# A change to a kernel

A Trainium2 kernel in raw Bass. Each change is traced through the code before it is run; then its result is given, and at the end why.

## The inputs

From the reference program:

~~~python
D_MODEL = 1024
BATCH = 1
SEQ = 128
DEPTH = 2
DEC_BATCH = 1
DEC_SEQ = 256
PAST_LEN = 128
GRID_W = 64
N_MIXERS = 2
N_HYENA_LAYERS = (DEPTH + 1) // 2
N_ATTN_LAYERS = DEPTH // 2
SHORT_CONV = 3
FILTER_HIDDEN = 64
N_BANDS = 16
POS_EMB_DIM = 1 + 2 * N_BANDS
DECAY_TARGET = 1e-2
FAST_DECAY_PCT = 0.3
SLOW_DECAY_PCT = 1.5
N_HEADS = 16
HEAD_DIM = D_MODEL // N_HEADS
WIN_ROWS = 8
WIN_COLS = 16
Q_BLOCK = 128
N_GROUPS = 4
EXPERTS_PER_GROUP = 4
N_EXPERTS = N_GROUPS * EXPERTS_PER_GROUP
TOP_K = 2
D_EXPERT = 512
DEEPNORM_ALPHA = (2 * DEPTH) ** 0.25
DEEPNORM_BETA = (8 * DEPTH) ** -0.25
LN_EPS = 1e-5
kernel_name = 'hybrid_hyena_natten_hmoe_diffusion_step'
~~~

The reference program's inputs, by name, type and shape:

~~~text
x_prompt: float32 [1, 128, 1024]
x_sample: float32 [1, 256, 1024]
cache_k: float32 [1, 1, 16, 128, 64]
cache_v: float32 [1, 1, 16, 128, 64]
c: float32 [1, 1024]
c_ctx: float32 [1024]
w_ada: float32 [2, 1024, 6144]
b_ada: float32 [2, 6144]
ln_g: float32 [2, 2, 1024]
ln_b: float32 [2, 2, 1024]
hy_w_in: float32 [1, 1024, 3072]
hy_b_in: float32 [1, 3072]
hy_conv_w: float32 [1, 3, 3072]
hy_conv_b: float32 [1, 3072]
hy_f_w1: float32 [1, 33, 64]
hy_f_b1: float32 [1, 64]
hy_f_w2: float32 [1, 64, 64]
hy_f_b2: float32 [1, 64]
hy_f_w3: float32 [1, 64, 2048]
hy_f_freq: float32 [1, 64]
hy_decay: float32 [1, 2048]
hy_d: float32 [1, 1024]
hy_w_out: float32 [1, 1024, 1024]
hy_b_out: float32 [1, 1024]
na_w_qkv: float32 [1, 1024, 3072]
na_b_qkv: float32 [1, 3072]
na_rpb: float32 [1, 16, 15, 31]
na_w_out: float32 [1, 1024, 1024]
na_b_out: float32 [1, 1024]
moe_w_group: float32 [2, 1024, 4]
moe_b_group: float32 [2, 4]
moe_w_expert: float32 [2, 1024, 16]
moe_b_expert: float32 [2, 16]
moe_w_up: float32 [2, 16, 1024, 1024]
moe_w_down: float32 [2, 16, 512, 1024]
~~~

## The kernel

This version passes the check below. Parts that the changes do not touch are left out, as marked.

~~~python
import itertools
import math
from contextlib import ExitStack
import numpy as np
import concourse.bass as bass
from concourse import mybir
D = 1024
KT = D // 128
PROMPT, SAMPLE = 128, 256
TOK = PROMPT + SAMPLE
TT = TOK // 128
COND = [0, 1, 1]
DEPTH = 2
# ... lines 14 to 17 left out
EXPERTS, GROUPS, PER_GROUP = 16, 4, 4
FE = 512
SLOT_TOK = 32
MAX_NB = TOK // SLOT_TOK
TERMS, Y_STEPS = 3, 6
MAX_BLOCKS = 2 * TOK // SLOT_TOK + EXPERTS
# ... lines 24 to 28 left out
TOKENS_AT = [slice(1, 1 + PROMPT), *(slice(PROMPT + 2 + k, PROMPT + 2 + k + 255, 2) for k in range(2))]
# ... lines 30 to 36 left out
DOTS = [[4, 5, 6, 7, 8, 10], [4, 5, 6, 7, 8, 9, 10, 11]]
# ... lines 38 to 45 left out
def place_weights():
    free, held, last, loads = list(range(RING)), [], {}, {}
    for name in LOAD_ORDER:
        n = PIECES.get(name, 1)
        W_AT[name] = len(W_SLOT)
        if name.startswith("moe"):
# ... lines 52 to 69 left out
def ending(l):
    return [(f"out{l}_00", 1), (f"out{l}_01", 1), (f"out{l}_10", 1), (f"xf{l}_0", 2), (f"out{l}_11", 1), (f"logit{l}_0", 1), (f"tok{l}_0", 2),
            (f"out{l}_20", 1), (f"xf{l}_1", 2), (f"out{l}_21", 1), (f"logit{l}_1", 1), (f"tok{l}_1", 2),
            (f"gf{l}", 1), (f"xf{l}_2", 2), (f"logit{l}_2", 1), (f"tok{l}_2", 2), (f"rank{l}", 1)]
# ... lines 74 to 103 left out
V_BIN, V_CW, V_CB = 128, 152, 224
V_LNG, V_LNB = 248, 280
V_COLS = 312
# ... lines 107 to 116 stand in the diff
NO_ROW = 65536
MC_COLS = MC_BLOCK + 1
FIRST = 4
FIRST_USUAL = 2 * FIRST
NB_CUM, NB_ALL, NB_ID, NB_COLS = EXPERTS, 2 * EXPERTS, 2 * EXPERTS + 1, 3 * EXPERTS + 1
def shape_constants():
    def tables(L):
        w = 2 * np.pi * (np.arange(L) + 0.5) / (2 * L)
        a = np.outer(np.arange(L), w)
# ... lines 126 to 128 left out
    by_parity = np.concatenate([np.arange(0, SAMPLE, 2), np.arange(1, SAMPLE, 2)])
    mirrored = np.concatenate([np.arange(128), SAMPLE - 1 - np.arange(128)])
# ... lines 131 to 135 left out
    for L in (PROMPT, SAMPLE):
        pos = np.arange(L, dtype=np.float32)[by_parity if L == SAMPLE else slice(None), None]
# ... lines 138 to 145 left out
    cols[:, 3:6] = 1.0
    cols[0, 3] = cols[0, 4] = 0.0
    moe = np.zeros((128, MC_COLS), np.float32)
# ... lines 149 to 155 stand in the diff
    moe[:, MC_BLOCK] = np.arange(128) // SLOT_TOK + NO_ROW
    return {"k_dft": dft, "k_moe": moe}, feat, cols
def side_by_side(A, feat, cols):
# ... lines 159 to 169 left out
    rows = {f"k_ada{l}": np.ascontiguousarray(A["w_ada"][l][:, 512 * DOTS[l][0]:512 * DOTS[l][-1] + 512].T) for l in range(DEPTH)}
    rows = {n: in_pieces(r, 4) for n, r in rows.items()}
    conds = np.concatenate([A["c_ctx"].reshape(-1), A["c"].reshape(-1)])
    return {"k_first": np.ascontiguousarray(first, np.float32), "k_mlp": mlp, "k_cond": np.ascontiguousarray(conds, np.float32), **rows}
# ... lines 174 to 183 left out
def neighbour_bias(rpb):
    col = np.arange(GRID_W)
    start = np.clip(col - WIN_COLS // 2, 0, GRID_W - WIN_COLS)
    band = (col[None] >= start[:, None]) & (col[None] < start[:, None] + WIN_COLS)
    row = np.arange(ROWS)
# ... lines 189 to 195 left out
def build(nc, A, y_prompt, y_sample, new_k, new_v):
    f32, i32, b16 = mybir.dt.float32, mybir.dt.int32, mybir.dt.bfloat16
# ... lines 198 to 201 left out
    with ctx:
        origin = (nc.sbuf_base + 31) // 32 * 32
        def at(name, shape, offset, dt=f32):
            return nc.alloc_sbuf_tensor_at(name, shape, dt, offset=origin + offset)
        RA = RING * 16384
        RX0 = RA + 12288 + 12384
        RTOK = RX0 + 12384
        RK = RTOK + 12288
        RM = RK + 24576
# ... lines 211 to 228 left out
        oh_tok = at("oh_tok", [128, 2, TT, SLOT_TOK], RK + 3072)
        in_weight = at("in_weight", [128, 2 * TT, LIST], RK + 3840)
# ... lines 231 to 235 left out
        tok = at("tok", [128, TT, D], RTOK)
# ... lines 237 to 252 left out
        rows = at("rows", [128, 2, D], RK)
# ... lines 254 to 277 left out
        mc = at("mc", [128, MC_COLS], RM + 4416)
        nbase = at("nbase", [128, 2 * EXPERTS], RM + 2752)
# ... lines 280 to 285 left out
        NBi = at("NBi", [128, NB_COLS], RM + 3296, i32)
        idxf = at("idxf", [128, 2, TT], RM + 4096)
        pos = at("pos", [128, TT, 16], RM + 4160)
        wk = at("wk", [128, 2, TT], RM + 4352)
        xgT = at("xgT", [128, KT, SLOT_TOK], RM + 5888)
        group_row = [at(f"group_row{b}", [128, 256], RK + 6144 + 1024 * b) for b in range(2)]
        sa = at("sa", [128, 128], RM + 7936)
        he = at("he", [128, 128], RM + 8448)
        heT = at("heT", [128, 128], RM + 8960)
# ... lines 295 to 301 stand in the diff
        list_f = at("list_f", [128, LIST], RM + 15552)
        eye_alpha = at("eye_alpha", [128, 128], RM + 14848)
        oh2 = at("oh2", [128, 2, TT, SLOT_TOK], RM + 12416)
        pick_group = at("pick_group", [128, 2 * TT], RM + 13184)
        pick_slot = at("pick_slot", [128, 2 * TT], RM + 13248)
        in_group = at("in_group", [128, 2 * TT, LIST], RM + 13312)
# ... lines 308 to 332 left out
        ps = [ctx.enter_context(nc.psum_tensor(f"bank{i}", [128, 512], f32)) for i in range(8)]
# ... lines 334 to 356 left out
        ex_ready, ex_done, M_ready, nb_ready, idx_ready = (
            sem(n) for n in ("ex_ready", "ex_done", "M_ready", "nb_ready", "idx_ready"))
# ... lines 359 to 366 left out
            sem(n) for n in ("spread_ready", "spread_evac", "wk_ready", "acc_ready", "eye_ready", "eps_ready"))
        y_out, tile2_scaled, tile2_done = sem("y_out"), sem("tile2_scaled"), sem("tile2_done")
        token_rows = [nc.dram_tensor(f"token_rows{l}", [4 * TOK, D // 4], f32).ap() for l in range(DEPTH)]
# ... lines 370 to 376 stand in the diff
            return (total >> 1) * 2 + 1
        def bank_at(t, o):
            return ps[2 + o][:, 256 * t:256 * t + 256] if t < 2 else ps[6 + o // 2][:, 256 * (o % 2):256 * (o % 2) + 256]
        def bank_spans(t):
            if t < 2:
                return [(bank_at(t, o), slice(256 * o, 256 * o + 256)) for o in range(4)]
            return [(ps[6 + h][:, :], slice(512 * h, 512 * h + 512)) for h in range(2)]
# ... lines 384 to 401 left out
        def _(sp):
# ... lines 403 to 416 left out
            def count_groups(l, e):
                groups = sp.value_load(NBi[0:1, NB_CUM + 1 + e:NB_CUM + 2 + e], min_val=1, max_val=MAX_BLOCKS)
                groups_through[l][e] = whole_pairs(groups) if e == EXPERTS - 1 else groups
            def piece_used(l, i):
# ... lines 421 to 425 left out
                else:
                    sp.wait_ge(moe_sems[l]["up_ready"], groups_through[l][e])
            def wait_slot_free(i):
                j = W_PREV[i]
                if j is None:
                    return
                for l in range(DEPTH):
                    m = W_AT[f"moe{l}"]
# ... lines 434 to 454 left out
            def experts(l):
                up, down = A["k_up"][l], A["k_down"][l]
                first = W_AT[f"moe{l}"]
# ... lines 458 to 460 left out
                for i in range(MOE_W):
                    e, c = divmod(i, 3)
                    if i == RING + EXTRA:
                        sp.wait_ge(nb_ready, l + 1)
# ... lines 465 to 486 left out
                    elif slot == RING:
                        sp.wait_ge(group_ready, G_AT[f"tok{l}_2"] + 2)
                        sp.wait_ge(ln_done, TT * (2 * l + 1))
                        sp.wait_ge(S["rows_sent"], 1)
                    elif slot == RING + 3:
                        sp.wait_ge(S["rows_stored"], 48)
                        sp.wait_ge(S["gathered"], 1)
                    elif slot == RING + 4:
                        sp.wait_ge(S["x_added"], 1)
# ... lines 496 to 499 left out
            def rows_after_experts(l):
                piece_used(l, max(i for i in range(MOE_W) if W_SLOT[W_AT[f"moe{l}"] + i] == RING + 2))
                for src, r in ((A["ln_g"][l, 1], 1), (A["ln_b"][l, 1], 2)):
                    sp.dma_start(rows_moe[:, r, :], bass.AP(src.tensor, src.offset, [[0, 128], [1, D]])).then_inc(rows_moe_in, 16)
# ... lines 504 to 530 left out
            sp.dma_start(dabs[0:1, :], bass.AP(A["hy_decay"].tensor, A["hy_decay"].offset, [[0, 1], [1, 2 * D]])).then_inc(dabs_in, 16)
# ... lines 532 to 539 left out
            for name in LOAD_ORDER[LOAD_ORDER.index("in_0"):LOAD_ORDER.index("out0")]:
                load_named(name)
                if name == "in_0":
                    sp.dma_start(dft[:], A["k_dft"]).then_inc(dft_in, 16)
                    sp.wait_ge(group_ready, G_AT["decay3"] + 1)
                    sp.dma_start(skip[0:1, :], bass.AP(A["hy_d"].tensor, A["hy_d"].offset, [[D, 1], [1, D]])).then_inc(skip_in, 16)
# ... lines 546 to 556 left out
            for h in range(2):
                hs = slice(h * 512, (h + 1) * 512)
                sp.wait_ge(tile2_done, h + 1)
                sp.dma_start(y_sample[0, 128:256, hs], x[:, 2, hs]).then_inc(y_out, 16)
            for h in range(2):
                hs = slice(h * 512, (h + 1) * 512)
                sp.wait_ge(ln_done, 3 * TT + 1 + h)
                sp.dma_start(y_prompt[0, :, hs], x[:, 0, hs]).then_inc(y_out, 16)
            for h in range(2):
                hs = slice(h * 512, (h + 1) * 512)
# ... lines 567 to 570 left out
        def _(pool):
            def row_to_all(dst, src, n):
                return pool.dma_start(dst, bass.AP(src.tensor, src.offset, [[0, 128], [1, n]]))
# ... lines 574 to 585 left out
            def mirrored(r):
                hs = slice(0, 512)
# ... lines 588 to 592 left out
            for n in range(5):
                h, q = divmod(n, 3)
                hs = slice(h * 512, (h + 1) * 512)
# ... lines 596 to 602 left out
            def load_rows(l, bias):
                row_to_all(rows[:, 0, :], bias, D).then_inc(bv_in, 16)
                row_to_all(rows[:, 1, :], A["ln_g"][l, 0], D).then_inc(rows_in, 16)
            def load_beta(l):
                row_to_all(row_beta[:], A["ln_b"][l, 0], D).then_inc(rows_in, 16)
            def moe_side(l):
# ... lines 609 to 613 left out
                pool.dma_start(mc[:], A["k_moe"]).then_inc(moe_in, 16)
                pool.wait_ge(var_ready, TT * (2 * l + 1))
                nc.gpsimd.memset(yt[:], 0.0).then_inc(S["yt_ready"], 1)
                nc.gpsimd.memset(ohT[:], 0.0).then_inc(S["ohT_ready"], 1)
                for t in range(TT):
                    for h in range(2):
                        wait_evacuated(pool, G_AT[f"tok{l}_{t}"] + h)
                    pool.dma_start(token_rows[l][512 * t:512 * t + 512, :].rearrange("(p j) n -> p (j n)", j=4), tok[:, t, :]
                                   ).then_inc(S["rows_stored"], 16)
                nc.gpsimd.memset(spare[:], 0.0).then_inc(S["rows_sent"], 1)
                picked = idxf[:].rearrange("p k t -> p (k t)")
                hots, hots_tok = (a[:].rearrange("p k t s -> p (k t) s") for a in (oh2, oh_tok))
                picks_step = itertools.count(1)
                def picks_link(ins):
                    ins.then_inc(S["picks_step"], 1)
                    pool.wait_ge(S["picks_step"], next(picks_step))
# ... lines 630 to 632 left out
                pool.wait_ge(S["oh_ready"], 1)
                picks_link(g.tensor_scalar(pick_group[:], picked, 1.0 / SLOT_TOK, 0.5 / SLOT_TOK - 0.5, ALU.mult, ALU.add))
                picks_link(g.tensor_scalar_add(pick_group[:], pick_group[:], whole))
                picks_link(g.tensor_scalar_add(pick_group[:], pick_group[:], -whole))
                picks_link(g.tensor_scalar(pick_slot[:], pick_group[:], -float(SLOT_TOK), None, ALU.mult))
                g.tensor_tensor(pick_slot[:], pick_slot[:], picked, ALU.add).then_inc(S["picks_ready"], 1)
# ... lines 639 to 646 stand in the diff
                    nc.gpsimd.tensor_tensor(spare[:], cols[:, 0:1], cols[:, 0:1], ALU.mult)
                    nc.gpsimd.indirect_dma_start(
                        out=group_row[b][:, :], out_offset=None, in_=token_rows[l][:, :],
# ... lines 650 to 666 stand in the diff
            moe_side(0)
            pool.wait_ge(acc_ready, 1)
            row_to_all(bv[:], A["na_b_qkv"][:, 2 * D:3 * D], D).then_inc(bv_in, 16)
# ... lines 670 to 686 left out
            for h in range(2):
                hs = slice(h * 512, (h + 1) * 512)
# ... lines 689 to 693 left out
        def _(pe):
# ... lines 695 to 704 left out
            def mm(out, lhsT, rhs, first=True, last=True):
                return nc.tensor.matmul(out, lhsT, rhs, start=first, stop=last)
            def keep_busy(free_bank, n):
                for _ in range(n):
                    mm(free_bank[:, 0:128], ident[:], ident[:])
            def cond_rows_of(k):
# ... lines 711 to 715 left out
                for j in range(KT):
                    q = slice(32 * (j % 4), 32 * (j % 4) + 32)
                    last = mm(out[q, :], scond[:, j, :], w[:, j, :], j < 4, j >= 4)
                last.then_inc(group_ready, 1)
            def cond_sum_of(k):
# ... lines 721 to 723 left out
                for f in range(4):
                    last = mm(out[:, 2 * f:2 * f + 2], arow_at[l][:, n0 % 2, f * 128:(f + 1) * 128], cond_sum[:])
                last.then_inc(group_ready, 1)
            def gates(name, l, first_col, conds=(0, 1)):
                for c in conds:
                    for h in range(2):
                        g = G_AT[name] + 2 * (c - conds[0]) + h
                        out = bank(g)
                        for j in range(4):
                            col = mod[l][:, first_col + 4 * h + j, c:c + 1]
                            last = nc.tensor.transpose(out[:, j * 128:(j + 1) * 128], col.to_broadcast([128, 128]), ident[:])
                        last.then_inc(group_ready, 1)
            def transpose_tiles(name, src, count):
                for j in range(count):
# ... lines 738 to 757 left out
            mm(bank(G_AT["mlp0"])[0:FH, 0:TOK], fw1, feat).then_inc(group_ready, 1)
            pe.wait_ge(row_ready, 1)
            pe.wait_ge(ones_ready, 1)
            def spread_decay(c):
                mm(bank(G_AT[f"decay{c}"])[:, :], ones[:], dabs[0:1, 512 * c:512 * c + 512]).then_inc(group_ready, 1)
# ... lines 763 to 771 left out
            mm(bank(G_AT["mlp1"])[:, 0:TOK], fw2, mh1[:]).then_inc(group_ready, 1)
# ... lines 773 to 876 left out
            def project_out(l, src):
# ... lines 878 to 892 left out
                def logits(t):
                    out = bank(G_AT[f"logit{l}_{t}"])
                    for h in range(2):
                        wait_evacuated(pe, G_AT[f"xf{l}_{t}"] + h)
                        for k in range(4 * h, 4 * h + 4):
                            last = mm(out[:, 0:100].rearrange("p (a n) -> p a n", n=20), hT[:, k, t * 128:(t + 1) * 128],
                                      wr[:, k:k + 1, :].to_broadcast([128, 5, 20]), k == 0, k == KT - 1)
                    last.then_inc(group_ready, 1)
                def rows_of(t):
                    turn_tile(f"tok{l}_{t}", lambda j, t: hT[:, j, t * 128:(t + 1) * 128], t)
# ... lines 903 to 917 left out
                for c in range(2):
                    for h in range(2):
                        for o in range(4):
                            col = mod[l][:, 40 + 2 * o + h, c:c + 1]
                            last = mm(out[32 * o:32 * o + 32, 256 * c + 128 * h:256 * c + 128 * h + 128],
                                      col.to_broadcast([128, 32]), ident[:])
                last.then_inc(group_ready, 1)
                keep_busy(bank(G_AT[f"xf{l}_2"]), 4)
                turn(2)
                keep_busy(bank(G_AT[f"logit{l}_2"]), 4)
                logits(2)
                rows_of(2)
            def moe(l):
                S = moe_sems[l]
                def add_x(strips):
                    for o in strips:
                        mm(ps[2 + o][:, :].rearrange("p (t n) -> p t n", t=2), eye_alpha[:], x[:, 0:2, 256 * o:256 * o + 256], True, False)
                wait_evacuated(pe, G_AT[f"tok{l}_1"] + 1)
# ... lines 936 to 943 left out
                tri, ones = mc[:, MC_TRI:MC_TRI + 128], mc[:, MC_ONES:MC_ONES + 128]
                mm(out[:, 0:64], tri, Msel[:].rearrange("p t e -> p (t e)"), True, False)
                for u in range(TT):
                    last = mm(out[:, 16 * u + 16:64].rearrange("p (t e) -> p t e", e=16), ones,
                              Msel[:, u:u + 1, :].to_broadcast([128, TT - u, 16]), False, u == TT - 1)
                last.then_inc(group_ready, 1)
                wait_evacuated(pe, G_AT[f"logit{l}_2"])
                for h in range(2):
                    wait_evacuated(pe, G_AT[f"tok{l}_2"] + h)
                pe.wait_ge(ln_done, TT * 2 * l + 3)
                for h in range(2):
                    last = mm(ps[6 + h][:, :], eye_alpha[:], x[:, 2, 512 * h:512 * h + 512], True, False)
                last.then_inc(S["x_added"], 1)
                keep_busy(ps[0], 4)
                wait_all_evacuated(pe, G_AT[f"rank{l}"] + 1)
                first = W_AT[f"moe{l}"]
                def add_term(r, term, end=False):
                    for o in range(4):
                        t = ((2, 0, 1), (0, 1, 2))[o % 2][r]
                        last = mm(bank_at(t, o), ohT[32 * o:32 * o + 32, t, :], yt[32 * o:32 * o + 32, term, :], False,
# ... lines 964 to 974 left out
                def combine_last(total):
                    keep_busy(ps[0], 4)
                    for term in range(TERMS):
                        if term < TERMS - 1:
                            pe.wait_ge(S["y_step"], total * Y_STEPS + 2 * term + 4)
                        else:
                            pe.wait_ge(S["yt_ready"], total + 1)
                        if term > 0:
                            pe.wait_ge(S["combined"], total * 2 + 3 * term)
                        for r in range(TT):
                            if r == 2:
                                pe.wait_ge(S["combined"], total * 2 + 3 * term + 1)
                            last = add_term(r, term, True)
                            if term < TERMS - 1 or r == 0:
# ... lines 989 to 994 stand in the diff
                    nb_next = groups_of(e + 1) if e < EXPERTS - 1 else None
                    def wait_piece(c):
                        wait_weights(pe, i0 + c)
                    wup = [w_view(i0 + c, 4, 1024) for c in range(2)]
                    wd = w_view(i0 + 2, 4, 1024)
                    groups = (0, nb) if e < EXPERTS - 1 else (0, whole_pairs(base + nb) - base)
                    with pe.Fori(*groups) as b:
                        before, w1 = base + b, base + b + 1
                        pe.wait_ge(S["xgT_ready"], w1)
                        for k in range(KT):
# ... lines 1005 to 1007 left out
                            for q in range(4):
                                last = mm(ps[0][32 * q:32 * q + 32, 0:256].rearrange("s (g n) -> s g n", n=32),
                                          xgT[:, k, :], w[:, q, :, :], k == 0, k == KT - 1)
                        last.then_inc(S["up_ready"], 1)
                        pe.wait_ge(S["ohT_ready"], w1)
# ... lines 1013 to 1015 left out
                        for q in range(4):
                            if q % 2 == 0:
                                pe.wait_ge(S["heT_ready"], before * 2 + 1 + q // 2)
                            for o in range(4):
                                last = mm(ps[1][32 * o:32 * o + 32, 0:256], heT[:, 32 * q:32 * q + 32],
                                          wd[:, q, 256 * o:256 * o + 256], q == 0, q == 3)
# ... lines 1022 to 1032 stand in the diff
                        pe.wait_ge(S["xgT_ready"], 1)
                    last = nc.tensor.transpose(ps[n // 4][:, n % 4 * 128:(n % 4 + 1) * 128],
                                               idxf[:, n // TT, n % TT:n % TT + 1].to_broadcast([128, 128]), ident[:])
                    if n == 3 or n == 5:
                        last.then_inc(spread_ready, 1)
                pe.wait_ge(spread_evac, 2 * l + 1)
                keep_busy(ps[0], 5)
                pe.wait_ge(spread_evac, 2 * l + 2)
                pe.wait_ge(S["picks_ready"], 2)
                pe.wait_ge(S["hot_ready"], 3)
                for n in range(2 * TT):
                    for j in range(4):
                        mm(ps[1][32 * j:32 * j + 32, 256:256 + LIST], oh_tok[:, n // TT, n % TT, :], in_group[:, n, :],
                           n == 0, n == 2 * TT - 1)
                for c in range(2):
                    picks = [n for n in range(2 * TT) if COND[n % TT] == c]
                    at_ = 256 + LIST * (1 + c)
                    for n in picks:
                        for j in range(4):
# ... lines 1052 to 1063 stand in the diff
                total = whole_pairs(total)
                pe.wait_ge(S["ohT_ready"], total + 1)
                combine_last(total)
            project_out(0, yT)
            moe(0)
# ... lines 1069 to 1076 left out
            keep_busy(ps[6], 4)
            pe.wait_ge(norm_done, 2 * TT + 4)
            turn_tile("xm1_0", x_block, 0)
            def value_steps(h, t, ks):
                w = w_view(W_AT[f"qkv_{4 + h}"], 8, 512)
                out = ps[bank_of(G_AT[f"v_{h}{t}"])]
                for k in ks:
                    last = mm(out[:, :], hT[:, k, t * 128:(t + 1) * 128], w[:, k, :], k == 0, k == KT - 1)
# ... lines 1085 to 1099 left out
            for s in range(4):
# ... lines 1101 to 1103 left out
                for f in range(4):
# ... lines 1105 to 1109 left out
                    for k in range(KT):
                        last = mm(out[:, 0:TOK], w[:, k, f * 128:(f + 1) * 128], hT[:, k, :], k == 0, k == KT - 1)
# ... lines 1112 to 1120 left out
            def scores(u):
# ... lines 1122 to 1137 left out
                d = [slice(DH * i, DH * i + DH) for i in range(2)]
                q = [qT[d[i], j, t * 128:(t + 1) * 128] for i in range(2)]
                if t == 0:
                    for i in range(2):
                        last = mm(S[i][:, 0:PROMPT], q[i], kT[d[i], j, 0:PROMPT])
                else:
                    for i in range(2):
                        mm(S[i][:, 0:SAMPLE], q[i], kT[d[i], j, PROMPT:TOK])
                    for i in range(2):
                        last = mm(S[i][:, SAMPLE:SAMPLE + PAST], q[i], kctxT[d[i], j, :])
# ... lines 1148 to 1214 left out
        def _(act):
# ... lines 1216 to 1219 left out
            def cond_rows_copied(k):
# ... lines 1221 to 1223 left out
                nc.scalar.activation(arow_at[l][:, n0 % 2, :], ps[bank_of(g)][:, :], ACT.Copy).then_inc(evacuated[g % 8], 1)
            def cond_sum_copied(k):
# ... lines 1226 to 1228 left out
                nc.scalar.activation(mod[l][:, 4 * n0:4 * n0 + 4, :].rearrange("p f c -> p (f c)"), ps[bank_of(g)][:, 0:8],
                                     ACT.Copy).then_inc(evacuated[g % 8], 1)
# ... lines 1231 to 1253 left out
            def spectrum_copied(q, r, h, g):
                wait_group(act, g)
                nc.scalar.activation(K[:, q, r, h * 512:(h + 1) * 512], ps[bank_of(g)][:, :], ACT.Copy).then_inc(evacuated[g % 8], 1)
# ... lines 1257 to 1302 left out
            for n in range(6):
                g = G_AT["ut"] + n
                wait_group(act, g)
                nc.scalar.activation(tok[:, n // 2, (n % 2) * 512:(n % 2 + 1) * 512], ps[bank_of(g)][:, :], ACT.Copy
# ... lines 1307 to 1312 left out
            for n in range(4):
# ... lines 1314 to 1317 left out
                nc.scalar.activation(gate[:, n // 2, (n % 2) * 512:(n % 2 + 1) * 512], ps[bank_of(g)][:, :], ACT.Copy
# ... lines 1319 to 1325 left out
            def center_tile(n, t):
                act.wait_ge(mean_ready, norm_place(n, t))
                spans = [(x[:, t, hs], hs) for hs in (slice(0, 512), slice(512, 1024))] if n % 2 == 0 else bank_spans(t)
# ... lines 1329 to 1340 left out
            def rows_of(l, t):
                for h in range(2):
                    g = G_AT[f"tok{l}_{t}"] + h
                    wait_group(act, g)
                    nc.scalar.activation(tok[:, t, :].rearrange("a (j m p) -> a m j p", j=4, m=KT)[:, 4 * h:4 * h + 4, :, :],
                                         ps[bank_of(g)][:, :].rearrange("a (m j p) -> a m j p", m=4, j=4), ACT.Copy
                                         ).then_inc(evacuated[g % 8], 1)
            def moe(l):
# ... lines 1349 to 1359 left out
                nc.scalar.activation(gate_s[:].rearrange("p c n -> p (c n)"), ps[bank_of(g)][:, :], ACT.Copy).then_inc(evacuated[g % 8], 1)
                nc.scalar.activation(eye_alpha[:], ident[:], ACT.Copy, scale=ALPHA).then_inc(eye_ready, 1)
                rows_of(l, 1)
                rows_of(l, 2)
                act.wait_ge(ex_ready, l + 1)
                nc.scalar.activation(ex[:], ex[:], ACT.Exp).then_inc(ex_done, 1)
# ... lines 1366 to 1371 stand in the diff
                    nc.scalar.activation(everywhere[:, cols_of], ps[b][:, 0:cols_of.stop - cols_of.start], ACT.Copy).then_inc(spread_evac, 1)
                act.wait_ge(nb_ready, l + 1)
                total = act.value_load(NBi[0:1, NB_ALL:NB_ALL + 1], min_val=EXPERTS, max_val=MAX_BLOCKS)
                gated(0)
                with act.Fori(1, whole_pairs(total)) as g:
# ... lines 1377 to 1391 left out
                center_tile(2 * l + 1, 1)
                if l == 0:
                    act.wait_ge(mod_ready, 5)
# ... lines 1395 to 1401 stand in the diff
            moe(0)
            condition_rows(1)
            for j in range(KT):
# ... lines 1405 to 1408 left out
            def values_out():
                for h in range(2):
                    wait_evacuated(act, G_AT[f"v_{h}0"])
                act.dma_start(new_v[0, 0].rearrange("h t d -> t h d"), tok[:, 0, :].rearrange("t (h d) -> t h d", d=DH)
                              ).then_inc(kv_out, 16)
            def keys_out():
                for h in range(2):
                    g = G_AT["kctx"] + h
                    wait_group(act, g)
                    nc.scalar.activation(kst[:, h * 512:(h + 1) * 512], ps[bank_of(g)][:, :], ACT.Copy).then_inc(evacuated[g % 8], 1)
# ... lines 1419 to 1422 left out
            def gates_copied(name, c):
                for h in range(2):
                    g = G_AT[name] + h
                    wait_group(act, g)
                    nc.scalar.activation(gate[:, c, h * 512:(h + 1) * 512], ps[bank_of(g)][:, :], ACT.Copy).then_inc(evacuated[g % 8], 1)
            units = TT * PAIRS
            def exponentials(u):
                for i in range(2):
                    m = slice(2 * u + i, 2 * u + i + 1)
# ... lines 1432 to 1441 left out
            def turned(u):
# ... lines 1443 to 1445 left out
                if u < PAIRS:
                    nc.scalar.activation(PT[:, u % 2, :, 0:128], ps[4][:, 0:256].rearrange("p (i n) -> p i n", i=2), ACT.Copy
                                         ).then_inc(pt_ready[0], 1)
                else:
                    nc.scalar.activation(PT[:, u % 2, 0, :], ps[4][:, 0:384], ACT.Copy).then_inc(pt_ready[0], 1)
# ... lines 1451 to 1468 left out
            moe(1)
            act.wait_ge(kv_out, 32)
        @block.vector
        def _(dve):
            v = nc.vector
            steps = [0]
            def link(ins):
                steps[0] += 1
                ins.then_inc(dve_step, 1)
                dve.wait_ge(dve_step, steps[0])
# ... lines 1479 to 1484 left out
            def cond_done(l, first, to, seg):
                if seg is not None:
                    wait_all_evacuated(dve, seg)
                link(v.tensor_tensor(mod[l][:, first:to, :], mod[l][:, first:to, :],
                                     VT[:, V_ADA + 48 * l + first:V_ADA + 48 * l + to].unsqueeze(2
                                     ).to_broadcast([128, to - first, 2]), ALU.add))
# ... lines 1491 to 1679 left out
            def residual(l):
# ... lines 1681 to 1687 left out
                def add_bias(t):
                    if t < 2:
                        link(v.tensor_tensor(flat, gate[:, t, :], rows[:, 0, :], ALU.mult))
                    link(v.scalar_tensor_tensor(out=x[:, t, :], in0=x[:, t, :], scalar=ALPHA, in1=flat, op0=ALU.mult, op1=ALU.add))
                def add_projection(t):
                    for h in range(OUT_W):
                        g = G_AT[f"out{l}_{t}{h}"]
                        hs = slice(h * 512, (h + 1) * 512)
# ... lines 1696 to 1703 left out
                for t in range(TT):
# ... lines 1705 to 1713 left out
                    affine_g(t, rows)
# ... lines 1715 to 1717 left out
            def first_of(dst, src, top):
                link(v.tensor_tensor(sc4[:], src, top.unsqueeze(2).to_broadcast([128, TT, 4]), ALU.is_equal))
                link(v.tensor_tensor(sc4[:], sc4[:], mc[:, MC_PREF:MC_PREF + 4].unsqueeze(1).to_broadcast([128, TT, 4]), ALU.mult))
                link(v.reduce_max(mx[:, 7, :], sc4[:], AX))
                link(v.tensor_tensor(dst, sc4[:], mx[:, 7, :].unsqueeze(2).to_broadcast([128, TT, 4]), ALU.is_equal))
            def moe(l):
# ... lines 1724 to 1730 left out
                link(v.tensor_tensor(pick, Lg[:, :, 4:20].rearrange("p t (g j) -> p t g j", g=4),
                                     ohg[:].unsqueeze(3).to_broadcast([128, TT, 4, 4]), ALU.mult))
# ... lines 1733 to 1738 left out
                for k, oh in enumerate((o1, o2)):
                    link(v.tensor_tensor(M12[:, k * TT:(k + 1) * TT, :].rearrange("p t (g j) -> p t g j", g=4),
                                         ohg[:].unsqueeze(3).to_broadcast([128, TT, 4, 4]),
                                         oh[:].unsqueeze(2).to_broadcast([128, TT, 4, 4]), ALU.mult))
                v.tensor_tensor(Msel[:, 0:TT, :], M12[:, 0:TT, :], M12[:, TT:2 * TT, :], ALU.add).then_inc(M_ready, 1)
                dve.wait_ge(M_ready, l + 1)
                link(v.tensor_tensor(ex[:, 0:12].rearrange("p (t g) -> p t g", t=TT), gl,
                                     mx[:, 0, :].unsqueeze(2).to_broadcast([128, TT, 4]), ALU.subtract))
# ... lines 1747 to 1757 left out
                link(v.tensor_scalar(nbase[:, 0:16], cnt, 1.0, 1.0 / SLOT_TOK, ALU.max, ALU.mult))
                link(v.tensor_scalar(nbase[:, 0:16], nbase[:, 0:16], 0.5 - 0.5 / SLOT_TOK, whole, ALU.add, ALU.add))
                link(v.tensor_scalar_add(nbase[:, 0:16], nbase[:, 0:16], -whole))
                link(v.tensor_tensor_scan(t96[:, 0, :], mc[:, MC_ONES:MC_ONES + 16], nbase[:, 0:16], 0.0, ALU.mult, ALU.add))
                link(v.tensor_tensor(nbase[:, 16:32], t96[:, 0, :], nbase[:, 0:16], ALU.subtract))
                v.scalar_tensor_tensor(out=pos[:], in0=nbase[:, 16:32].unsqueeze(1).to_broadcast([128, TT, 16]),
                                       scalar=float(SLOT_TOK), in1=rk, op0=ALU.mult, op1=ALU.add).then_inc(evacuated[g % 8], 1)
                wait_evacuated(dve, g)
                def picks():
                    link(v.tensor_tensor(t96[:].rearrange("p (k t) e -> p k (t e)", k=2), M12[:].rearrange("p (k t) e -> p k (t e)", k=2),
                                         pos[:].rearrange("p t e -> p (t e)").unsqueeze(1).to_broadcast([128, 2, 16 * TT]), ALU.mult))
                    return v.tensor_reduce(idxf[:].rearrange("p k t -> p (k t)"), t96[:], AX, ALU.add)
                link(picks())
                def slots_hot(slot):
                    return v.tensor_tensor(oh2[:].rearrange("p k t s -> p (k t) s"),
                                           mc[:, MC_IOTA:MC_IOTA + SLOT_TOK].unsqueeze(1).to_broadcast([128, 2 * TT, SLOT_TOK]),
# ... lines 1774 to 1781 stand in the diff
                iota, order = mc[:, MC_IOTA:MC_IOTA + EXPERTS], mc[:, MC_ORDER:MC_ORDER + EXPERTS]
                blocks = nbase[:, 0:16]
                link(v.scalar_tensor_tensor(out=order_key[:], in0=blocks, scalar=float(EXPERTS), in1=iota, op0=ALU.mult, op1=ALU.subtract))
                link(v.tensor_scalar(turn_sign[:], nbase[:, EXPERTS + FIRST:EXPERTS + FIRST + 1], FIRST_USUAL + 0.5, -2.0, ALU.is_gt, ALU.mult))
                link(v.scalar_tensor_tensor(out=order_key[:], in0=order_key[:], scalar=turn_sign[:], in1=order_key[:],
                                            op0=ALU.mult, op1=ALU.add))
                link(v.tensor_tensor(pairs[0][:, 0:late, 0:late], order_key[:, FIRST:].unsqueeze(1).to_broadcast([128, late, late]),
                                     order_key[:, FIRST:].unsqueeze(2).to_broadcast([128, late, late]), ALU.is_gt))
                link(v.tensor_reduce(order_rank[:, FIRST:], pairs[0][:, 0:late, 0:late], AX, ALU.add))
                link(v.tensor_scalar(order_rank[:, FIRST:], order_rank[:, FIRST:], 2.0, 0.5 - late, ALU.mult, ALU.add))
                v.tensor_copy(order_at[:, 0:FIRST], order[:, 0:FIRST])
                link(v.scalar_tensor_tensor(out=order_at[:, FIRST:], in0=order_rank[:, FIRST:], scalar=-1.0, in1=order_rank[:, FIRST:],
                                            op0=ALU.mult, op1=ALU.min))
                link(v.tensor_tensor(pairs[0][:], order_at[:].unsqueeze(1).to_broadcast(square),
                                     order_at[:].unsqueeze(2).to_broadcast(square), ALU.is_lt))
                link(v.tensor_tensor(pairs[1][:], pairs[0][:], blocks.unsqueeze(1).to_broadcast(square), ALU.mult))
                link(v.tensor_reduce(base_new[:], pairs[1][:], AX, ALU.add))
                link(v.tensor_tensor(base_new[:], base_new[:], nbase[:, 16:32], ALU.subtract))
                link(v.scalar_tensor_tensor(out=pos[:], in0=base_new[:].unsqueeze(1).to_broadcast([128, TT, 16]),
                                            scalar=float(SLOT_TOK), in1=pos[:], op0=ALU.mult, op1=ALU.add))
# ... lines 1802 to 1807 stand in the diff
                def arranged(at_, what):
                    link(v.tensor_tensor(pairs[1][:], pairs[0][:], what.unsqueeze(1).to_broadcast(square), ALU.mult))
                    link(v.tensor_reduce(nbs[:, at_:at_ + EXPERTS], pairs[1][:], AX, ALU.add))
                arranged(0, blocks)
                dve.wait_ge(S["picks_ready"], 1)
                slots_hot(pick_slot[:]).then_inc(S["hot_ready"], 1)
                v.tensor_tensor(in_group[:], mc[:, MC_IOTA:MC_IOTA + LIST].unsqueeze(1).to_broadcast([128, 2 * TT, LIST]),
                                pick_group[:].unsqueeze(2).to_broadcast([128, 2 * TT, LIST]), ALU.is_equal).then_inc(S["hot_ready"], 1)
                dve.wait_ge(S["hot_ready"], 2)
                dve.wait_ge(wk_ready, l + 1)
                v.tensor_tensor(in_weight[:], in_group[:], wk[:].rearrange("p k t -> p (k t)").unsqueeze(2).to_broadcast([128, 2 * TT, LIST]),
                                ALU.mult).then_inc(S["hot_ready"], 1)
                arranged(NB_ID, iota)
                link(v.tensor_tensor_scan(t96[:, 0, :], mc[:, MC_ONES:MC_ONES + 16], nbs[:, 0:16], 0.0, ALU.mult, ALU.add))
                link(v.tensor_copy(nbs[:, NB_ALL:NB_ALL + 1], t96[:, 0, 15:16]))
                link(v.tensor_tensor(nbs[:, NB_CUM:NB_CUM + EXPERTS], t96[:, 0, :], nbs[:, 0:16], ALU.subtract))
                v.tensor_copy(NBi[:], nbs[:]).then_inc(nb_ready, 1)
                dve.wait_ge(S["list_summed"], 1)
                link(v.tensor_scalar(list_f[:], ps[1][:, 256:256 + LIST], mc[:, MC_BLOCK:MC_BLOCK + 1], None, ALU.add))
                v.tensor_copy(list_i[:], list_f[:]).then_inc(S["list_ready"], 1)
                link(v.tensor_copy(slot_weight[:].rearrange("p c n -> p (c n)"), ps[1][:, 256 + LIST:256 + 3 * LIST]))
                v.tensor_copy(srow[:], mc[:, MC_ROW:MC_ROW + 1]).then_inc(S["srow_ready"], 1)
                v.memset(credit[:, 2:3], 0.0).then_inc(S["y_step"], Y_STEPS)
                dve.wait_ge(spread_evac, 2 * (l + 1))
                dve.wait_ge(nb_ready, l + 1)
                total = dve.value_load(NBi[0:1, NB_ALL:NB_ALL + 1], min_val=EXPERTS, max_val=MAX_BLOCKS)
                def half_gated(g, h):
                    cols_of = slice(64 * h, 64 * h + 64)
                    v.tensor_tensor(he[:, cols_of], sa[:, cols_of], ps[0][:, 128 + 64 * h:192 + 64 * h], ALU.mult).then_inc(S["he_ready"], 1)
                    dve.wait_ge(S["he_ready"], g * 2 + 1 + h)
                    v.transpose(heT[:, cols_of], he[:, cols_of]).then_inc(S["heT_ready"], 1)
                def group(g, b, count):
                    step = g * Y_STEPS + Y_STEPS
# ... lines 1841 to 1847 stand in the diff
                    weight = [slot_weight[:, c, bass.ds(g, 1)] for c in range(2)]
                    v.tensor_scalar(slot_gate[:], gate_s[:, 0, :], weight[0], None, ALU.mult).then_inc(S["y_step"], 1)
                    dve.wait_ge(S["combined"], g * 2 + 2)
                    dve.wait_ge(S["oh_first_ready"], g + 1)
                    v.scalar_tensor_tensor(out=ohT[:].rearrange("p t n -> p (t n)"), in0=pos_all[:, 1, :], scalar=srow[:],
                                           in1=oh_first[:], op0=ALU.is_equal, op1=ALU.add).then_inc(S["ohT_ready"], 1)
                    dve.wait_ge(S["y_step"], step + 1)
                    v.scalar_tensor_tensor(out=slot_gate[:], in0=gate_s[:, 1, :], scalar=weight[1], in1=slot_gate[:],
                                           op0=ALU.mult, op1=ALU.add).then_inc(S["y_step"], 1)
                    v.tensor_scalar_add(srow[:], srow[:], float(SLOT_TOK)).then_inc(S["srow_ready"], 1)
                    dve.wait_ge(S["y_ready"], g + 1)
                    dve.wait_ge(S["y_step"], step + 2)
                    v.tensor_tensor(yv[:], ps[1][:, 0:256], slot_gate[:], ALU.mult).then_inc(S["y_step"], 1)
                    dve.wait_ge(S["y_step"], step + 3)
                    v.tensor_copy(yt[:, 0, :], yv[:]).then_inc(S["y_step"], 1)
                    dve.wait_ge(S["y_step"], step + 4)
                    v.tensor_tensor(yv[:], yv[:], yt[:, 0, :], ALU.subtract).then_inc(S["y_step"], 1)
                    dve.wait_ge(S["y_step"], step + 5)
# ... lines 1866 to 1878 stand in the diff
                    for i, (src, _) in enumerate(spans):
                        link(v.bn_stats(st[:, t, i, :], src))
                        if t == 0 and i == 1:
                            center(2 * l + 1, 2)
# ... lines 1883 to 1889 left out
            moe(0)
# ... lines 1891 to 1894 left out
            def values(h, t):
                g = G_AT[f"v_{h}{t}"]
                hs = slice(h * 512, (h + 1) * 512)
                wait_group(dve, g)
                v.tensor_tensor(tok[:, t, hs], ps[bank_of(g)][:, :], bv[:, hs], ALU.add).then_inc(evacuated[g % 8], 1)
# ... lines 1900 to 2009 left out
~~~

## The check

Each version is built for the chip and then run in the instruction-level simulator with its race detector on. The run must end, and the outputs must be finite and agree with the reference within bounds. A version can fail by a data race, a semaphore race, a deadlock, NaN or inf, wrong values, a read of memory that it has not written, or a refusal by the build. The simulator fills memory that was never written with NaN and refuses most reads of bytes that still belong to an earlier tile.

## Change 1, to the kernel above

~~~diff
--- before.py
+++ after.py
@@ -107,10 +107,11 @@
 MLP_W1, MLP_W2, MLP_COL = TOK, TOK + FH, TOK + 3 * FH
 MLP_COLS = MLP_COL + 3
 DFT_COLS = 2048
+IOTA = 64
 MC_TRI, MC_ONES, MC_PREF = 0, 128, 256
 MC_IOTA = MC_PREF + 4
 LIST = MAX_BLOCKS + 4
-MC_ROW = MC_IOTA + LIST
+MC_ROW = MC_IOTA + IOTA
 MC_ORDER = MC_ROW + 1
 MC_TOK = MC_ORDER + EXPERTS
 MC_BLOCK = MC_TOK + 2 * TT
@@ -149,7 +150,7 @@
     moe[:, MC_TRI:MC_TRI + 128] = np.triu(np.ones((128, 128)), 1)
     moe[:, MC_ONES:MC_ONES + 128] = 1.0
     moe[:, MC_PREF:MC_PREF + 4] = [4, 3, 2, 1]
-    moe[:, MC_IOTA:MC_IOTA + LIST] = np.arange(LIST)
+    moe[:, MC_IOTA:MC_IOTA + IOTA] = np.arange(IOTA)
     moe[:, MC_ROW] = np.arange(128) % SLOT_TOK
     moe[:, MC_ORDER:MC_ORDER + EXPERTS] = np.arange(EXPERTS) - (EXPERTS - 0.5)
     moe[:, MC_TOK:MC_TOK + 2 * TT] = 4 * (128 * (np.arange(2 * TT) % TT)[None, :] + np.arange(128)[:, None]) - NO_ROW
@@ -295,7 +296,9 @@
         yv = at("yv", [128, 256], RM + 9472)
         yt = at("yt", [128, 3, 256], RM + 10496, b16)
         slot_weight = at("slot_weight", [128, 2, LIST], RM + 12032)
-        hot = at("hot", [128, TT, SLOT_TOK], RM + 12032)
+        hot = at("hot", [128, TT, 2 * SLOT_TOK], RM + 12032)
+        oh_early = at("oh_early", [128, 2, TT, 2 * SLOT_TOK], RM + 7936)
+        NBfix = at("NBfix", [128, FIRST], RM + 3808, i32)
         list_i = at("list_i", [128, LIST], RM + 15360, i32)
         rows_now = [at(f"rows_now{b}", [128, 1], RM + 15744 + 32 * b, i32) for b in range(2)]
         spare = at("spare", [128, 1], RM + 15808)
@@ -370,7 +373,7 @@
         moe_sems = []
         for l in range(DEPTH):
             moe_sems.append({n: sem(f"{n}{l}") for n in (
-                "oh_pair", "oh_ready", "gathered", "picks_ready", "list_summed", "list_ready", "hot_ready", "picks_step", "rows_named", "rows_stored", "x_added", "rows_sent", "rows_cleared", "rows0_in", "rows1_in", "xgT_ready", "up_ready", "sa_ready",
+                "oh_pair", "oh_ready", "gathered", "picks_ready", "list_summed", "list_ready", "hot_ready", "picks_step", "rows_named", "rows_stored", "x_added", "fixed_counted", "row1_copied", "rows_sent", "rows_cleared", "rows0_in", "rows1_in", "xgT_ready", "up_ready", "sa_ready",
                 "he_ready", "heT_ready", "y_ready", "y_step", "yt_ready", "oh_first_ready", "ohT_ready", "srow_ready", "combined")})
         block = ctx.enter_context(nc.Block())
         def whole_pairs(total):
@@ -639,8 +642,7 @@
                 pool.wait_ge(S["hot_ready"], 1)
                 g.tensor_tensor(hots_tok, hots, mc[:, MC_TOK:MC_TOK + 2 * TT].unsqueeze(2).to_broadcast([128, 2 * TT, SLOT_TOK]),
                                 ALU.mult).then_inc(S["picks_ready"], 1)
-                for b in range(2):
-                    nc.gpsimd.memset(group_row[b][:], 0.0).then_inc(S["rows_cleared"], 1)
+                nc.gpsimd.memset(group_row[0][:], 0.0).then_inc(S["rows_cleared"], 1)
                 def load_group(n, column, b):
                     nc.gpsimd.tensor_copy(rows_now[b][:], list_i[:, column]).then_inc(S["rows_named"], 1)
                     pool.wait_ge(S["rows_named"], n)
@@ -650,17 +652,16 @@
                         in_offset=bass.IndirectOffsetOnAxis(ap=rows_now[b][:, :], axis=0),
                         bounds_check=4 * TOK - 1, oob_is_err=False).then_inc(S[f"rows{b}_in"], 16)
                 pool.wait_ge(S["rows_stored"], 48)
-                pool.wait_ge(S["rows_cleared"], 2)
+                pool.wait_ge(S["rows_cleared"], 1)
                 pool.wait_ge(S["list_ready"], 1)
-                load_group(1, slice(1, 2), 1)
-                load_group(2, slice(2, 3), 0)
+                load_group(1, slice(2, 3), 0)
                 pool.wait_ge(nb_ready, l + 1)
                 pool.wait_ge(evacuated[G_AT[f"gf{l}"] % 8], G_AT[f"gf{l}"] // 8 + 1)
                 total = pool.value_load(NBi[0:1, NB_ALL:NB_ALL + 1], min_val=EXPERTS, max_val=MAX_BLOCKS)
                 with pool.Fori(0, total >> 1) as i:
                     for b in range(2):
                         pool.wait_ge(S["xgT_ready"], i * 2 + b + 2)
-                        load_group(i * 2 + b + 3, bass.ds(i * 2 + b + 3, 1), 1 - b)
+                        load_group(i * 2 + b + 2, bass.ds(i * 2 + b + 3, 1), 1 - b)
             pool.wait_ge(group_ready, G_AT["inv"] + KT)
             load_rows(0, A["hy_b_out"])
             load_beta(0)
@@ -989,6 +990,10 @@
                                 last.then_inc(S["combined"], 1)
                     last.then_inc(acc_ready, 1)
                 def groups_of(e):
+                    if e < FIRST:
+                        pe.wait_ge(S["fixed_counted"], 1)
+                        return pe.value_load(NBfix[0:1, e:e + 1], min_val=1, max_val=MAX_NB)
+                    pe.wait_ge(nb_ready, l + 1)
                     return pe.value_load(NBi[0:1, bass.ds(e, 1)], min_val=1, max_val=MAX_NB)
                 def expert(e, nb, base):
                     i0 = first + 3 * e
@@ -1022,11 +1027,13 @@
                         last.then_inc(S["y_ready"], 1)
                     return nb_next
                 pe.wait_ge(S["oh_ready"], 1)
-                for t in range(TT):
+                for b, t in itertools.product(range(2), range(TT)):
                     for j in range(4):
-                        last = mm(ps[1][32 * j:32 * j + 32, 0:256], hot[:, t, :], tok[:, t, 256 * j:256 * j + 256], t == 0, t == TT - 1)
+                        last = mm(ps[1][32 * j:32 * j + 32, 256 * b:256 * b + 256], hot[:, t, SLOT_TOK * b:SLOT_TOK * (b + 1)],
+                                  tok[:, t, 256 * j:256 * j + 256], t == 0, t == TT - 1)
                 last.then_inc(S["gathered"], 1)
-                keep_busy(ps[0], 11)
+                nb, total = groups_of(0), 0
+                keep_busy(ps[0], 3)
                 pe.wait_ge(idx_ready, l + 1)
                 for n in range(2 * TT):
                     if n == 4:
@@ -1052,12 +1059,6 @@
                             last = mm(ps[1][32 * j:32 * j + 32, at_:at_ + LIST], oh2[:, n // TT, n % TT, :], in_weight[:, n, :],
                                       n == picks[0], n == picks[-1])
                 last.then_inc(S["list_summed"], 1)
-                keep_busy(ps[0], 6)
-                pe.wait_ge(nb_ready, l + 1)
-                pe.wait_ge(S["srow_ready"], 1)
-                nb, total = groups_of(0), 0
-                pe.wait_ge(S["ohT_ready"], 1)
-                pe.wait_ge(S["list_ready"], 1)
                 for e in range(EXPERTS):
                     nb_next = expert(e, nb, total)
                     nb, total = nb_next, nb + total
@@ -1366,6 +1367,8 @@
                 def gated(g):
                     act.wait_ge(S["up_ready"], g + 1)
                     nc.scalar.activation(sa[:], ps[0][:, 0:128], ACT.Silu).then_inc(S["sa_ready"], 1)
+                act.wait_ge(S["gathered"], 1)
+                nc.scalar.activation(group_row[1][:], ps[1][:, 256:512], ACT.Copy).then_inc(S["row1_copied"], 1)
                 everywhere = pos_all[:].rearrange("p k t -> p (k t)")
                 for b, cols_of in enumerate((slice(0, 512), slice(512, 2 * TOK))):
                     act.wait_ge(spread_ready, 2 * l + b + 1)
@@ -1395,7 +1398,7 @@
                     modulate_upper("xm1_0", 1, 0, 8, 0)
                     modulate_upper("xm1_1", 1, 0, 8, 1)
                 for b in range(2):
-                    act.wait_ge(S[f"rows{b}_in"], ((total >> 1) + 1) * 16)
+                    act.wait_ge(S[f"rows{b}_in"], ((total >> 1) + 1 - b) * 16)
                 nc.scalar.activation(sd[:, 1, 0:1], credit[:, 7:8], ACT.Copy).then_inc(rows_landed, 1)
             act.wait_ge(eps_ready, 1)
             act.wait_ge(mod_ready, 3)
@@ -1774,8 +1777,11 @@
                                            slot.unsqueeze(2).to_broadcast([128, 2 * TT, SLOT_TOK]), ALU.is_equal)
                 def turned(src):
                     v.transpose(xgT[:].rearrange("p m s -> p (m s)"), src).then_inc(S["xgT_ready"], 1)
-                link(slots_hot(idxf[:].rearrange("p k t -> p (k t)")))
-                v.tensor_tensor(hot[:], oh2[:, 0, :, :], oh2[:, 1, :, :], ALU.add).then_inc(S["oh_ready"], 1)
+                link(v.tensor_tensor(oh_early[:].rearrange("p k t s -> p (k t) s"),
+                                     mc[:, MC_IOTA:MC_IOTA + IOTA].unsqueeze(1).to_broadcast([128, 2 * TT, IOTA]),
+                                     idxf[:].rearrange("p k t -> p (k t)").unsqueeze(2).to_broadcast([128, 2 * TT, IOTA]), ALU.is_equal))
+                v.tensor_tensor(hot[:], oh_early[:, 0, :, :], oh_early[:, 1, :, :], ALU.add).then_inc(S["oh_ready"], 1)
+                v.tensor_copy(NBfix[:], nbase[:, 0:FIRST]).then_inc(S["fixed_counted"], 1)
                 dve.wait_ge(S["oh_ready"], 1)
                 late = EXPERTS - FIRST
                 square = [128, EXPERTS, EXPERTS]
@@ -1802,6 +1808,7 @@
                 picks().then_inc(idx_ready, 1)
                 dve.wait_ge(idx_ready, l + 1)
                 dve.wait_ge(S["gathered"], 1)
+                dve.wait_ge(S["row1_copied"], 1)
                 turned(ps[1][:, 0:256])
                 link(v.tensor_tensor(pairs[0][:], order_at[:].unsqueeze(1).to_broadcast(square),
                                      order.unsqueeze(2).to_broadcast(square), ALU.is_equal))
@@ -1841,7 +1848,8 @@
                     dve.wait_ge(S["sa_ready"], g + 1)
                     half_gated(g, 0)
                     half_gated(g, 1)
-                    dve.wait_ge(S[f"rows{b}_in"], count * 16)
+                    if count is not None:
+                        dve.wait_ge(S[f"rows{b}_in"], count * 16)
                     turned(group_row[b][:])
                     dve.wait_ge(S["srow_ready"], g + 1)
                     v.tensor_scalar(oh_first[:], pos_all[:, 0, :], srow[:], None, ALU.is_equal).then_inc(S["oh_first_ready"], 1)
@@ -1866,13 +1874,13 @@
                     v.tensor_copy(yt[:, 1, :], yv[:]).then_inc(S["y_step"], 1)
                     dve.wait_ge(S["y_step"], step + 6)
                     v.tensor_tensor(yt[:, 2, :], yv[:], yt[:, 1, :], ALU.subtract).then_inc(S["yt_ready"], 1)
-                group(0, 1, 1)
+                group(0, 1, None)
                 group(1, 0, 1)
                 with dve.Fori(1, total >> 1) as i:
-                    group(i * 2, 1, i + 1)
+                    group(i * 2, 1, i)
                     group(i * 2 + 1, 0, i + 1)
                 with dve.Fori(total >> 1, (total + 1) >> 1) as i:
-                    group(i * 2, 1, i + 1)
+                    group(i * 2, 1, i)
                 dve.wait_ge(acc_ready, l + 1)
                 for t in LAST_ORDER:
                     spans = bank_spans(t)
~~~

### Trace

1. The hunks in order.
   - Constants: `IOTA = 64`, `MC_ROW = MC_IOTA + IOTA`; the `moe` table gets 64 iota columns.
   - Buffers: `hot` widens to 64 slots; `oh_early` at RM+7936; `NBfix` at RM+3808.
   - Semaphores: `fixed_counted` and `row1_copied`, per layer.
   - Pool: clears only `group_row[0]`, drops the load of group 1, renumbers loads.
   - PE: `groups_of` reads `NBfix` for e < 4; the gather fills all of `ps[1]`; four waits before the experts go.
   - ACT: copies `ps[1][:, 256:512]` to `group_row[1]`; final row waits become `(total >> 1) + 1 - b`.
   - DVE: builds `oh_early`, `hot`, `NBfix`; waits `row1_copied`; row counts change to `None` and `i`.

2. Does the wider table fit? MC_IOTA = 260, MC_ROW = 324, MC_ORDER = 325, MC_TOK = 341, MC_BLOCK = 347, MC_COLS = 348. That is 1392 bytes, RM+4416 to 5808, and `xgT` starts at 5888. LIST = 40 + 4 = 44, so `in_group` still finds iota values 0..43. No printed buffer lies in 5728..5808; some allocations are left out.

3. `hot` is 3·64·4 = 768 bytes, 12032..12800, and `oh2` is 12416..13184. Does an `oh2` write destroy `hot` before PE reads it? The first `oh2` write is now `slots_hot(pick_slot[:])`. DVE gets there after `dve.wait_ge(S["gathered"], 1)`, which PE raises on the last gather matmul. Pool reads `hots` only after `hot_ready` 1, raised by that write. `slot_weight`, 12032..12384, is written after `list_summed`, later still. The overlap is ordered.

4. `oh_early` is 2·3·64·4 = 1536 bytes, 7936..9472, exactly `sa`, `he` and `heT`; `yv` starts at 9472. ACT writes `sa` after `up_ready`, which needs `xgT_ready` 1, raised by DVE after its own `oh_ready` wait, hence after the sum has read `oh_early`. In layer 1 the previous users have finished through the layer's own chain. `link` completes the compare before the add reads it.

5. `NBfix` is 16 bytes at 3808..3824, between `NBi` (ends 3492) and `idxf` (4096). The neighbours in that gap are left out. The write reads `nbase[:, 0:4]`, linked complete earlier, and PE waits `fixed_counted` 1 before `value_load`. The semaphores are per layer, so layer 1 cannot be satisfied by layer 0.

6. Are these counts right after the reordering of experts? `order` is iota − 15.5, so the first four keys are −15.5..−12.5. Late keys: rank r gives 2r − 11.5, and `min(-v, v)` yields −11.5 down to −0.5 in magnitude, all above −12.5. Positions 0..3 are therefore always experts 0..3. Each has at least one group, because `cnt` is maxed with 1, so groups 0 and 1 lie within them and their slots 0..63 are the same in the first `idxf` as in the final one. The early gather may use it.

7. Gather into `ps[1]`: `itertools.product(range(2), range(TT))` puts b outside. For each quadrant j, columns 0..255 get t = 0, 1, 2 to completion, then columns 256..511 start. The Trainium skill's PSUM page says a starting matmul clears the written-bits of the whole bank × quadrant, not the data. The b = 0 sum is already closed when b = 1 starts, so nothing accumulates on lost bits. All 128 partitions and both halves are written before ACT reads. The operand slice is 32 columns, and its output is one quadrant.

8. Bank 1 now has an ACT reader. Does it meet DVE or PE? ACT waits `gathered`, then copies and raises `row1_copied`; DVE's `turned(ps[1][:, 0:256])` waits for that. PE's spread transposes n = 4, 5 into `ps[1]` wait `xgT_ready` 1, which follows. n = 0..3 and `keep_busy(ps[0], 3)` use bank 0. So the two readers, which the same page says collide even in disjoint columns, are serialised.

9. Does ACT's copy close a cycle? ACT passes `ex_ready`, then needs only `gathered`. PE needs `oh_ready`, from DVE before it reaches `row1_copied`. ACT then waits `spread_ready`, whose n = 4, 5 part needs DVE's turn, already released. No cycle.

10. `group_row[1]` is RK+7168..8192, inside `rows`. Its earlier reader printed is `affine_g(t, rows)` in DVE's residual, before `oh_ready`. `gathered` carries that order to ACT.

11. Row counts. Pool: load 1 puts group 2 in buffer 0. Trip i = 0 loads number 2 (group 3, buffer 1) after `xgT_ready` 2, then number 3 (group 4, buffer 0) after 3. `rows_named` runs 1, 2, 3. DVE group 0 turns `group_row[1]`, giving `xgT_ready` 2, then group 1 waits rows0 ≥ 16 and gives 3. Trip i = 1: group 2 waits rows1 ≥ 16 (group 3), group 3 waits rows0 ≥ 32 (group 4). With total = 17: eight Pool trips, rows1 reaches 128, rows0 144; the tail group 16 waits rows1 ≥ 128. ACT waits 144 and 128. With total = 40 the last column is 42 < 44. All match.

12. Unwritten rows: `group_row[0]` is cleared before its DMA, `group_row[1]` is fully written by ACT. Skipped out-of-range rows leave finite values. `rows_cleared` now totals 1 and the printed wait asks 1.

13. Removed PE waits: `nb_ready`, `srow_ready`, `ohT_ready`, `list_ready`. `groups_of(4)`, called in `expert(3)`, waits `nb_ready` itself; DVE raises it without needing any expert group. `ohT_ready` is awaited in the loop as `w1`.

14. `srow_ready` came after DVE's reads of `ps[1]` for `list_f` and `slot_weight`. Can PE's down projection now overwrite or collide with them? Before it the up matmuls write `ps[0]`, and at q = 0 PE waits `heT_ready` ≥ 1. DVE raises that in `half_gated`, later than the linked `slot_weight` copy. So the bank 1 writes still come after. Lines 1013 to 1015 are left out and cannot be tested.

15. Bank 0 reuse by the earlier up projection: ACT's spread copy from `ps[0]` is covered by `spread_evac` 2l + 2, awaited before the list matmuls. `yt` zeros precede `ohT_ready` 1 on Pool, and PE has also waited `picks_ready` 2 from Pool.

16. Weighing: no fault is met. The riskiest access is the early start on bank 1 after `srow_ready` and `list_ready` vanish, closed by the `heT_ready` wait at q = 0. What remains open is left-out allocation near RM+3808, RM+5728 and RM+7936, and lines 1013 to 1015. A pass is expected.

Verdict before the run: it passes the check (chance of passing: 80 in 100).

### Result

The version passed the check. It also gave the right result on a Trainium2 chip.

## Why change 1 passed

A near version deadlocked:

~~~text
DeadlockException: Deadlock detected!
simulate(): machine quiescent with 65 timeline(s) still parked — deadlock:
  core 0 I-10242: parked on SemWait { wait: SyncWait { sync_type: semaphore, id: 134, ant_name: Some("sb_ready"), wait_mode: sem_ge_imm, wait_value: Some(2), wait_reg: None }, receive_overhead_ns: 11 }
  core 0 I-1524: parked on SemWait { wait: SyncWait { sync_type: semaphore, id: 139, ant_name: Some("rows_landed"), wait_mode: sem_ge_imm, wait_value: Some(1), wait_reg: None }, receive_overhead_ns: 35 }
[cut]
~~~

From that version to this one:

~~~diff
--- before.py
+++ after.py
@@ -1399,5 +1399,5 @@
                     modulate_upper("xm1_1", 1, 0, 8, 1)
                 for b in range(2):
-                    act.wait_ge(S[f"rows{b}_in"], ((total >> 1) + 1) * 16)
+                    act.wait_ge(S[f"rows{b}_in"], ((total >> 1) + 1 - b) * 16)
                 nc.scalar.activation(sd[:, 1, 0:1], credit[:, 7:8], ACT.Copy).then_inc(rows_landed, 1)
             act.wait_ge(eps_ready, 1)
~~~

The change most easily breaks in the row counts. Pool no longer loads group 1: ACT fills `group_row[1]` with its copy from `ps[1][:, 256:512]`, and `row1_copied` orders that copy before DVE's use. Buffer 1 therefore gets one DMA fewer than buffer 0.

Only `load_group(1, slice(2, 3), 0)` stands before the Pool loop, and each of the `total >> 1` trips loads each buffer once. So `rows0_in` ends at ((total >> 1) + 1) * 16 and `rows1_in` at (total >> 1) * 16. With total = 17 that is 144 and 128. DVE's counts were lowered to match: `None`, then `i` for buffer 1, while buffer 0 keeps `i + 1`.

ACT's closing wait agrees through `((total >> 1) + 1 - b) * 16`. The near version asked `((total >> 1) + 1) * 16` of both buffers, hence 144 of a semaphore that stops at 128, a shortfall of 16 for every total. ACT then never issues the copy that increments `rows_landed`, and the message shows a timeline parked on `rows_landed` at 1. The message is cut and does not print the wait on `rows1_in` itself; the one differing line ties them. The deciding rule, that a wait must not exceed all the increments issued, comes from the code.

The trace in hindsight. Step 11 decided it: it recounted Pool's loads, DVE's waits and ACT's 144 and 128, which is exactly where the near version hung. Step 16 ranked bank 1 as the riskiest access, and step 14 closes that soundly, since the linked `slot_weight` copy precedes `half_gated` on DVE. The doubts left to unprinted lines were the allocations near `NBfix`, the longer `mc` table and `oh_early` (steps 2, 5, 16) and the lines in `expert` (step 14). The pass shows no fault there in the check, and separately the chip gave the right result.

To carry over. When one buffer's first load is replaced by an engine copy, recount that buffer's semaphore over the prologue and all loop trips, and check every waiter against the new total, including a closing wait on another engine.
